# A change to a kernel

A Trainium2 kernel in raw Bass. Each change is traced through the code before it is run; then its result is given, and at the end why.

## The inputs

From the reference program:

~~~python
D_MODEL = 1024
BATCH = 1
SEQ = 512
DEPTH = 2
PLE_DIM = 256
D_FF = 2816
HEAD_DIM = 64
QBLK = 128
NUM_BUCKETS = 32
MAX_DISTANCE = 128
NEG = -1e30
FORCE = 1e6
EPS = 1e-6
NSA_HEADS = 6
NSA_KV_HEADS = 2
NSA_GROUP = NSA_HEADS // NSA_KV_HEADS
CMP_BLOCK = 32
CMP_STRIDE = 16
CMP_HIDDEN = 256
SLC_BLOCK = 64
N_SELECT = 16
WINDOW = 512
DIFF_HEADS = 4
DIFF_QK_DIM = HEAD_DIM // 2
HGRN_HEADS = 6
HGRN_KEY_DIM = 64
HGRN_VAL_DIM = 64
HGRN_CHUNK = 64
NSA_WIDTH = NSA_HEADS * HEAD_DIM
KV_WIDTH = NSA_KV_HEADS * HEAD_DIM
DIFF_WIDTH = DIFF_HEADS * HEAD_DIM
HGRN_WIDTH = HGRN_HEADS * HGRN_VAL_DIM
HGRN_KEY_WIDTH = HGRN_HEADS * HGRN_KEY_DIM
MIX_WIDTH = NSA_WIDTH + DIFF_WIDTH + HGRN_WIDTH
N_BIAS_HEADS = NSA_HEADS + DIFF_HEADS
IN_SIZES = (NSA_WIDTH, KV_WIDTH, KV_WIDTH, KV_WIDTH, KV_WIDTH, KV_WIDTH, KV_WIDTH, NSA_HEADS * 3,
            DIFF_WIDTH, DIFF_WIDTH, DIFF_WIDTH,
            HGRN_KEY_WIDTH, HGRN_KEY_WIDTH, HGRN_WIDTH, HGRN_WIDTH)
~~~

The reference program's inputs, by name, type and shape:

~~~text
x: float32 [1, 512, 1024]
p: float32 [2, 1, 512, 256]
rel_bias: float32 [32, 10]
hgrn_lb_logits: float32 [2, 384]
ffn1_norm: float32 [2, 1024]
ffn1_w_gate: float32 [2, 1024, 2816]
ffn1_w_up: float32 [2, 1024, 2816]
ffn1_w_down: float32 [2, 2816, 1024]
mix_norm: float32 [2, 1024]
w_in: float32 [2, 1024, 3474]
w_out: float32 [2, 1024, 1024]
nsa_q_norm: float32 [2, 64]
nsa_k_norm: float32 [2, 3, 64]
nsa_cmp_pos: float32 [2, 2, 32, 64]
nsa_cmp_w1: float32 [2, 2, 2048, 256]
nsa_cmp_w2: float32 [2, 2, 256, 64]
diff_q_norm: float32 [2, 32]
diff_k_norm: float32 [2, 32]
diff_lambda: float32 [2, 4, 32]
diff_subln: float32 [2, 64]
hgrn_out_norm: float32 [2, 64]
ffn2_norm: float32 [2, 1024]
ffn2_w_gate: float32 [2, 1024, 2816]
ffn2_w_up: float32 [2, 1024, 2816]
ffn2_w_down: float32 [2, 2816, 1024]
ple_norm: float32 [2, 1024]
ple_w_gate: float32 [2, 1024, 1024]
ple_w_proj: float32 [2, 256, 1024]
ple_post_norm: float32 [2, 1024]
~~~

## The kernel

This version passes the check below. Parts that the changes do not touch are left out, as marked.

~~~python
import math
from contextlib import ExitStack
import numpy as np
import concourse.bass as bass
from concourse import mybir
from concourse.alu_op_type import AluOpType as ALU
ACT = mybir.ActivationFunctionType
AX = mybir.AxisListType
F32 = mybir.dt.float32
F32R = mybir.dt.float32r
U32 = mybir.dt.uint32
P = 128
D_MODEL, SEQ, DEPTH, PLE_DIM, D_FF = 1024, 512, 2, 256, 2816
HEAD = 64
# ... lines 15 to 17 left out
NSA_HEADS, NSA_KV, GROUP = 6, 2, 3
# ... lines 19 to 22 left out
DIFF_HEADS, DIFF_QK = 4, 32
HGRN_HEADS = 6
KT = D_MODEL // P
FT = D_FF // P
QT = SEQ // P
THIRDS = ((0, 8), (8, 15), (15, 22))
BIAS_HEADS = NSA_HEADS + DIFF_HEADS
LINE = P + SEQ
WIDE = KT * P
SLOTS = 3
# ... lines 33 to 93 left out
LOADED = (0, 1, 2, 5, 6, 7)
HALVED = 4
LATE_SQUARES = 5
MIXED_AT = {5: (0, 1, 5), 6: (6, 7), 7: (2,)}
SHARED = ((1, 0), (1, 1), (1, 2), (1, 3), (0, 3))
# ... lines 99 to 104 stand in the diff
        if name == "mix":
            for group in "CAB":
                nat = [("nat" + group, c) for c in range(4)] if group in NAT else []
                own = [(tile,) for tile in GROUP_OF[group]]
                order += nat + own if group == "A" else own + nat
# ... lines 110 to 116 stand in the diff
    order += [("ple_gate", dt) for dt in range(KT)]
    return order
CHUNKS = chunk_order()
CHUNK = {key: n for n, key in enumerate(CHUNKS)}
NCHUNKS = len(CHUNKS)
EVERY = [(layer, key) for layer in range(DEPTH) for key in CHUNKS]
# ... lines 123 to 128 stand in the diff
    if key[0].endswith("_down"):
        a, b = THIRDS[key[2]]
        return (b - a) * P
    if key[0] == "wout_early":
        return len(LOADED) * P
# ... lines 134 to 141 left out
class Counts:
    def __init__(self, nc, ctx, known):
        self.nc, self.ctx, self.known, self.layer = nc, ctx, known, 0
        self.sems, self.n, self.seen, self.bank, self.frees, self.slot = {}, {}, {}, {}, {}, {}
# ... lines 146 to 151 left out
    def tick(self, kind, *key, frees=None, layer=None):
        key = (self.layer if layer is None else layer, *key)
        self.n[kind] = self.n.get(kind, 0) + 1
        assert (kind, *key) not in self.seen, (kind, *key)
        self.seen[(kind, *key)] = self.n[kind]
        if frees is not None:
            content = (self.layer, frees)
            assert content not in self.frees, content
            self.frees[content] = (kind, *key)
        return self.sem(kind), 1
    def done(self, kind, *key, layer=None):
        if not self.known:
            return self.sem(kind), 1
        return self.sem(kind), self.known["seen"][(kind, self.layer if layer is None else layer, *key)]
    def freed(self, content, layer=None):
# ... lines 167 to 170 left out
    def facts(self):
        return {"kinds": sorted(k for k in self.sems if k != "any"), "seen": self.seen, "frees": self.frees,
                "bank": self.bank, "slot": self.slot}
def layers(nc, a, known):
    nc.disable_value_cache = True
    ctx = ExitStack()
    with ctx:
        def sem(name):
            return ctx.enter_context(nc.semaphore(name))
        place = {"at": 16512}
        def sb(name, shape, dt=F32):
            size = int(np.prod(shape[1:])) * 4
            t = nc.alloc_sbuf_tensor_at(name, shape, dt, offset=place["at"])
            place["at"] += (size + 63) // 64 * 64
            assert place["at"] <= 229344, (name, place["at"])
            return t
        x = sb("x_res", [P, KT, SEQ])
        xh, xl = sb("xh", [P, KT, SEQ], F32R), sb("xl", [P, KT, SEQ], F32R)
        raw = sb("raw", [P, SLOTS, WIDE])
        wh, wl = sb("wh", [P, SLOTS, WIDE], F32R), sb("wl", [P, SLOTS, WIDE], F32R)
        const = sb("const", [P, NCONST])
        lmask = sb("lmask", [P, 7, P])
        cols, ends = sb("cols", [P, NCOLS]), sb("ends", [P, DEPTH, len(ENDS) * KT])
        small = sb("small", [P, NSMALL])
        rb, acc = sb("rb", [P, SEQ]), sb("acc", [P, SEQ])
        sq = sb("sq", [P, 2, SEQ])
        region = place["at"]
# ... lines 198 to 205 stand in the diff
        pg = sb("pg", [P, 2, SEQ])
        place["at"] = region
        mixed = sb("mixed", [P, KT, SEQ])
        gates = sb("gates", [P, QT, 18])
        z = sb("z", [P, 3, SEQ])
        zs, rn = sq, [sb("rn", [P, SEQ]), acc]
        kc, vc = sb("kc", [P, 2 * CPAD]), sb("vc", [P, P])
        group_a = place["at"]
# ... lines 214 to 217 left out
        biasB_at = place["at"]
# ... lines 219 to 277 left out
        def col(name, k=0, n=1):
            at = COLS[name][0] + k
            if name in ENDS:
                at = ENDS.index(name) * KT + k
                return ends[:, counts.layer, at:at + n]
            return cols[:, at:at + n]
# ... lines 284 to 294 left out
        raw_full = [sem(f"raw_full{b}") for b in range(SLOTS)]
# ... lines 296 to 305 left out
        counts = Counts(nc, ctx, known)
        tick, done, freed = counts.tick, counts.done, counts.freed
        def bank_of(content):
            if not known:
                return main[0]
            which, n = known["bank"][(counts.layer, content)]
            return (main, side)[which][n % 4]
        def turned_places(u, h, bank, a, b):
            if u >= NSA_HEADS:
                return dpT[:, a:b], bank[:, 0:b - a]
            if u >= HALVED:
# ... lines 317 to 322 stand in the diff
            if key[0] in TILES:
                return a["w_in_t"][layer, TILES.index(key[0])]
            if key[0].endswith("_down"):
                lo, hi = THIRDS[key[2]]
                return a[key[0]][layer, key[1], :, lo * P:hi * P]
            if key[0] == "wout_early":
                w = a["wout"][layer, key[1]]
                return bass.AP(w.tensor, w.offset, [[WIDE, P], [LOADED[3] * P, 2], [1, 3 * P]])
# ... lines 331 to 334 left out
        with nc.Block() as block:
            @block.sync
            def _(sp):
# ... lines 338 to 354 left out
                for c, (layer, key) in enumerate(EVERY):
                    if c >= SLOTS:
                        sp.wait_ge(*done(low_half(c - SLOTS), c - SLOTS, layer="all"))
                    to, came = raw[:, c % SLOTS, 0:chunk_width(key)], source(key, layer)
                    if c < 2:
                        to, came = to[:, WIDE // 2:WIDE], came[:, WIDE // 2:WIDE]
                    if key[0].startswith("wout"):
                        to = to.rearrange("p (d c) -> p d c", d=2)
# ... lines 363 to 386 left out
            def _(pool):
                nc.gpsimd.memset(tab[BUCKETS:BUCKETS + 1, :], NEG).then_inc(tab_ready, 1)
                for layer in range(DEPTH):
# ... lines 390 to 396 left out
                    for p in range(3):
                        for lev in range(LEVELS):
# ... lines 399 to 408 left out
                            cut = "p (b two l) -> p b two l"
# ... lines 410 to 423 left out
            def _(pe):
                turn, held = {0: 0, 1: 0, 2: 0}, {}
                def take(content, which=1, at=None):
                    if which == 2:
                        which, at = SHARED[turn[2] % len(SHARED)]
                        turn[2] += 1
                    elif at is None:
                        at = turn[which] % 4
                        turn[which] += 1
                    if (which, at) in held:
                        layer, old = held[which, at]
                        pe.wait_ge(*freed(old, layer=layer))
                    held[which, at] = (counts.layer, content)
                    counts.bank[(counts.layer, content)] = (which, at)
                    return (main, side)[which][at]
                def three(out, lh, ll, rh, rl, start, stop, **kw):
                    nc.tensor.matmul(out, lh, rh, start=start, stop=False, **kw)
                    nc.tensor.matmul(out, lh, rl, start=False, stop=False, **kw)
                    return nc.tensor.matmul(out, ll, rh, start=False, stop=stop, **kw)
# ... lines 443 to 446 left out
                def from_x(key, stage=None, at=None, order=tuple(range(KT)), read=False):
# ... lines 448 to 457 left out
                    mm.then_inc(*tick("product", key))
# ... lines 459 to 469 left out
                def opening_pair(name):
                    keys = [(name + part, 0) for part in ("_gate", "_up")]
                    outs_, weights = [take(key, 0) for key in keys], {}
                    for ks in OPENING:
                        for key, out in zip(keys, outs_):
                            c = CHUNK[key]
                            for k in ks:
                                if counts.layer == 0 and k in (0, KT // 2):
                                    pe.wait_ge(*(done("weights_lo", c, layer="all") if k else done("half_lo", c)))
                                    weights[key] = wh[:, c, :], wl[:, c, :]
                                if key not in weights:
                                    weights[key] = chunk(key)
                                h, l = weights[key]
                                if key == keys[0]:
                                    pe.wait_ge(*done("x_lo", name, k))
                                w = slice(k * P, (k + 1) * P)
# ... lines 486 to 496 stand in the diff
                            sum_squares(name)
                        from_x((name + "_up", ft))
                    for dt in range(KT):
                        out = take((name + "_down", dt), 0)
                        for third, (lo, hi) in enumerate(THIRDS):
                            key = (name + "_down", dt, third)
                            h, l = chunk(key)
                            for f in range(lo, hi):
                                if dt == 0:
                                    pe.wait_ge(*done("h_lo", name, f))
                                fs = slice((f - lo) * P, (f - lo + 1) * P)
                                mm = three(out[:], h[:, fs], l[:, fs], ffh[:, f, :], ffl[:, f, :], f == 0,
                                           f == FT - 1)
                            if third < 2:
                                mm.then_inc(*tick("product", key))
                        mm.then_inc(*tick("product", key))
# ... lines 513 to 542 left out
                def level(p, lev):
# ... lines 544 to 560 left out
                    for n, (to, m, o, s, t, w) in enumerate(parts):
                        for hh in range(2):
                            rows = slice(64 * hh, 64 * hh + 64)
                            first = hf[rows, p, :] if lev < 0 else zv[rows, g % 2, :]
                            second = hq[rows, p, :] if lev < 0 else zv[rows, g % 2, :]
# ... lines 566 to 788 left out
                def out_early(dt, ks=EARLY):
                    if ks[0] == EARLY[0]:
                        which, at = (2, None) if dt % 2 else (0, 1)
# ... lines 792 to 872 left out
                for layer in range(DEPTH):
# ... lines 874 to 880 left out
                    for h2 in range(2):
# ... lines 882 to 884 left out
                        for d in range(4):
# ... lines 886 to 889 left out
                            mm.then_inc(*(tick("product", key) if d == 3 else tick("product", key, d)))
# ... lines 891 to 897 left out
            def _(act):
                at = {"hi": 0, "logs": False}
                def log_tables():
                    if not at["logs"]:
                        nc.scalar.preload_act_table_set("natural_log_exp_and_others")
                        at["logs"] = True
                def split(upto):
# ... lines 905 to 910 stand in the diff
                            before, key = EVERY[c - SLOTS]
                            act.wait_ge(*done("product", key, layer=before))
                        nc.scalar.activation(wh[:, c % SLOTS, 0:n], raw[:, c % SLOTS, 0:n],
                                             ACT.Copy).then_inc(*tick("weights_hi", c, layer="all"))
                        at["hi"] += 1
                def split_x(stage, gain, k):
                    nc.scalar.activation(xh[:, k, :], x[:, k, :], ACT.Identity, bias=0.0,
                                         scale=col(gain, k)).then_inc(*tick("x_hi", stage, k))
                def square(norm, k, operand):
                    n = (counts.layer * len(NORMS) + NORMS.index(norm)) * KT + k
                    if n >= 2:
                        m = n - 2
                        before, m = m // (KT * len(NORMS)), m % (KT * len(NORMS))
                        act.wait_ge(*done("squares_added", NORMS[m // KT], max(m % KT, 1), layer=before))
                    nc.scalar.activation(sq[:, k % 2, :], operand,
                                         ACT.Square).then_inc(*tick("squared", norm, k))
                def factor(name, out):
                    log_tables()
                    act.wait_ge(*done("squares", name))
                    nc.scalar.activation(out, bank_of(("squares", name))[:], ACT.Ln, bias=const_("eps"),
                                         scale=1.0 / D_MODEL).then_inc(
                                             *tick("factor_ln", name, frees=("squares", name)))
                    act.wait_ge(*done("factor_ln", name))
                    nc.scalar.activation(out, out, ACT.Exp, scale=-0.5).then_inc(*tick("factor", name))
# ... lines 935 to 942 left out
                def head_factor(name, width, n=SEQ):
# ... lines 944 to 946 left out
                    out = rn[k % 2][:, 0:n]
                    act.wait_ge(*done(*key))
                    if k >= 2:
                        act.wait_ge(*done(*NORM_READER[norm_order[k - 2]]))
                    nc.scalar.activation(out, bank_of(key)[:, 0:n], ACT.Ln, bias=const_("eps"),
# ... lines 952 to 959 stand in the diff
                            split(c + AHEAD)
# ... lines 961 to 974 stand in the diff
                                line_out, 16)
                        if name == "ffn1" and ft == 1:
                            if counts.layer == 0:
                                act.wait_ge(ends_in[0], 32)
# ... lines 979 to 986 left out
                    for dt in range(KT):
# ... lines 988 to 992 left out
                        if name == "ffn2" and dt == 3:
                            act.wait_ge(emb_in, 16 * (counts.layer + 1))
                            for k in range(2):
                                nc.scalar.activation(embh[:, k, :], emb[:, k, :],
                                                     ACT.Copy).then_inc(*tick("emb_hi", k))
                def project(group, step):
# ... lines 999 to 1012 left out
                    if step == len(names) + 3:
                        act.wait_ge(*done("product", ("nat" + group, 3)))
                        act.wait_ge(*done("factor_turned"))
                        for t in (0, 2):
# ... lines 1017 to 1021 left out
                            nc.scalar.activation(gates[:, t, :], o[:, 384:402], ACT.Copy,
                                                 scale=sm("rt", t)).then_inc(
# ... lines 1024 to 1027 left out
                        nc.scalar.activation(gates[:], gates[:], ACT.Exp,
                                             scale=-1.0).then_inc(*tick("gate_exp"))
                def forget_gate(p):
# ... lines 1031 to 1039 left out
                    nc.scalar.activation(ta[:], ta[:], ACT.Ln,
                                         bias=const_("one")).then_inc(*tick("forget", p, 2))
# ... lines 1042 to 1046 left out
                    nc.scalar.activation(tb[:], tb[:], ACT.Ln,
                                         bias=const_("one")).then_inc(*tick("forget", p, 5))
                    act.wait_ge(*done("log_input", p))
                    nc.scalar.activation(f, f, ACT.Exp).then_inc(*tick("forget", p, 6))
                def decay(g):
# ... lines 1052 to 1062 left out
                    before = {0: tot[0], 2: tot[2]} if lev == 7 else {0: sm("t01", p), 1: tot[1]}
                    behind = {1: 0.0, 3: 0.0} if lev == 7 else {2: 0.0, 3: tot[2]}
                    for t in range(QT):
                        ts = slice(t * P, (t + 1) * P)
                        if t in before:
                            ins = nc.scalar.activation(e[:, ts], c[:, ts], ACT.Exp, bias=before[t],
                                                       scale=-1.0)
                        else:
                            ins = nc.scalar.activation(e[:, ts], c[:, ts], ACT.Exp, bias=behind[t])
                        ins.then_inc(*(tick("decay", p, lev) if t == QT - 1 else tick("decay", p, lev, t)))
                def far_scores(p, lev):
                    parts = ((0, 0, 1), (5, 1, 2)) if lev == 7 else ((1, 0, 2), (3, 2, 4))
                    for hh in range(2):
# ... lines 1076 to 1081 left out
                        for n, (to, lo, hi) in enumerate(parts):
                            nc.scalar.activation(
                                soff[:, hh, to * P:(to + hi - lo) * P], bank_of(key)[:, lo * P:hi * P],
                                ACT.Copy).then_inc(*tick("far_scores", p, lev, hh, n,
                                                         frees=key if n else None))
# ... lines 1087 to 1312 left out
                def first_half(c, half):
                    cut = slice(half * WIDE // 2, (half + 1) * WIDE // 2)
# ... lines 1315 to 1330 left out
                for layer in range(DEPTH):
# ... lines 1332 to 1357 left out
                    for dt in range(KT):
# ... lines 1359 to 1361 left out
                        act.wait_ge(*(done("product", key) if d == 3 else done("product", key, d)))
                        nc.scalar.activation(emby[:, dt, :], bank_of(("ple_out", dt))[:],
                                             ACT.Copy).then_inc(*tick("emb_y", dt, frees=("ple_out", dt)))
# ... lines 1365 to 1371 left out
                    for dt in range(KT):
                        split(CHUNK[("ple_gate", dt)] + AHEAD)
# ... lines 1374 to 1379 left out
                        next_x((KT - 1,))
            @block.vector
            def _(dve):
                at = {"lo": 0}
                def split(upto):
# ... lines 1385 to 1390 stand in the diff
                        n = chunk_width(EVERY[c][1])
                        dve.wait_ge(*done("weights_hi", c, layer="all"))
                        nc.vector.tensor_tensor(wl[:, c % SLOTS, 0:n], raw[:, c % SLOTS, 0:n],
                                                wh[:, c % SLOTS, 0:n], ALU.subtract).then_inc(
                                                    *tick("weights_lo", c, layer="all"))
                        at["lo"] += 1
                def split_x(stage, gain, k):
                    dve.wait_ge(*done("x_hi", stage, k))
                    nc.vector.scalar_tensor_tensor(out=xl[:, k, :], in0=x[:, k, :], scalar=col(gain, k),
                                                   in1=xh[:, k, :], op0=ALU.mult,
                                                   op1=ALU.subtract).then_inc(*tick("x_lo", stage, k))
                def add_square(norm, k):
# ... lines 1403 to 1405 left out
                    if k == 1:
# ... lines 1407 to 1410 left out
                        ins = nc.vector.tensor_tensor(acc[:], sq[:, 0, :], sq[:, 1, :], ALU.add)
                    else:
                        dve.wait_ge(*done("squares_added", norm, k - 1))
                        ins = nc.vector.tensor_tensor(acc[:], acc[:], sq[:, k % 2, :], ALU.add)
                    ins.then_inc(*tick("squares_added", norm, k))
                def link(ins):
                    at["link"] = at.get("link", 0) + 1
                    ins.then_inc(*tick("link", at["link"]))
                    dve.wait_ge(*done("link", at["link"]))
                def small_exponents():
# ... lines 1421 to 1430 left out
                    V.tensor_scalar(sm("gsub"), col("subln"), col("sub0"), None,
                                    ALU.mult).then_inc(*tick("gains", 5))
# ... lines 1433 to 1437 left out
                    V.tensor_reduce(sm("e", 6, 2), l2, AX.X, ALU.add).then_inc(*tick("gains", 7))
                    V.tensor_tensor(sm("e", 0, 3), col("lb", 0, 3), sm("max", 0, 3),
                                    ALU.subtract).then_inc(*tick("gains", 8))
                    V.tensor_tensor(sm("e", 3, 3), col("lb", 3, 3), sm("max", 0, 3),
                                    ALU.subtract).then_inc(*tick("exponents"))
                def small_logarithms():
# ... lines 1444 to 1446 left out
                    V.tensor_scalar(sm("nlam"), sm("nlam"), col("lam0"), None,
                                    ALU.subtract).then_inc(*tick("gains", 9))
                    link(V.tensor_tensor(sm("tot", 0, 3), sm("e", 0, 3), sm("e", 3, 3), ALU.add))
                    link(V.reciprocal(sm("rec", 0, 3), sm("tot", 0, 3)))
                    link(V.tensor_tensor(sm("e", 0, 3), sm("e", 0, 3), sm("rec", 0, 3), ALU.mult))
                    link(V.tensor_tensor(sm("e", 3, 3), sm("e", 3, 3), sm("rec", 0, 3), ALU.mult))
                    link(V.tensor_tensor(sm("lb", 0, 3), sm("e", 0, 3), sm("e", 3, 3), ALU.add))
                    link(V.tensor_tensor(sm("lb", 0, 3), sm("lb", 0, 3), sm("e", 0, 3), ALU.subtract))
                    link(V.tensor_scalar(sm("lb", 0, 3), sm("lb", 0, 3), col("flag"), None, ALU.mult))
                    link(V.tensor_scalar(sm("lb", 3, 3), sm("lb", 0, 3), -1.0, 1.0, ALU.mult, ALU.add))
                    V.tensor_scalar(sm("li", 0, 6), sm("lb", 0, 6), 0.0, NEG, ALU.is_le,
                                    ALU.mult).then_inc(*tick("gains", 10))
                    V.tensor_scalar(sm("lc", 0, 6), sm("lb", 0, 6), 2.0 ** -60, None,
# ... lines 1460 to 1467 stand in the diff
                            dve.wait_ge(*done("product", (name + "_gate", ft)))
                            if ft == 0:
                                dve.wait_ge(*done("factor", name))
                            if ft >= 2:
                                dve.wait_ge(*done("h", name, ft - 2))
                            nc.vector.tensor_tensor(fg[:, ft % 2, :], bank_of((name + "_gate", ft))[:], rb[:],
# ... lines 1474 to 1483 stand in the diff
                            if ft >= 2:
                                dve.wait_ge(*done("h_lo", name, ft - 2))
                            nc.vector.tensor_tensor(fu[:, ft % 2, :], bank_of((name + "_up", ft))[:], rb[:],
                                                    ALU.mult).then_inc(
                                *tick("up_scaled", name, ft, frees=(name + "_up", ft)))
                            dve.wait_ge(*done("up_scaled", name, ft))
# ... lines 1490 to 1495 stand in the diff
                            small_logarithms()
                    for dt in range(KT):
                        for third in range(3):
                            split(CHUNK[(name + "_down", dt, third)] + AHEAD)
                        dve.wait_ge(*done("product", (name + "_down", dt, 2)))
                        nc.vector.scalar_tensor_tensor(out=x[:, dt, :], in0=bank_of((name + "_down", dt))[:],
                                                       scalar=0.5, in1=x[:, dt, :], op0=ALU.mult,
                                                       op1=ALU.add).then_inc(
                            *tick("x_new", name, dt, frees=(name + "_down", dt)))
# ... lines 1505 to 1507 left out
                        if name == "ffn2" and dt == 3:
                            for k in range(2):
                                dve.wait_ge(*done("emb_hi", k))
                                nc.vector.tensor_tensor(embl[:, k, :], emb[:, k, :], embh[:, k, :],
                                                        ALU.subtract).then_inc(*tick("emb_lo", k))
                def scaled(name, out):
                    dve.wait_ge(*done("product", (name,)))
                    nc.vector.tensor_tensor(out, bank_of((name,))[:], rb[:],
                                            ALU.mult).then_inc(*tick("scaled", name, frees=(name,)))
# ... lines 1517 to 1974 left out
NORMS = ["ffn1", "mix", "ffn2", "ple", "post"]
# ... lines 1976 to 1992 left out
        at, n = CONST[name]
# ... lines 1994 to 2032 left out
    cut = dict(zip(names, np.split(w, np.cumsum(widths)[:-1].tolist(), axis=2)))
# ... lines 2034 to 2086 left out
~~~

## The check

Each version is built for the chip and then run in the instruction-level simulator with its race detector on. The run must end, and the outputs must be finite and agree with the reference within bounds. A version can fail by a data race, a semaphore race, a deadlock, NaN or inf, wrong values, a read of memory that it has not written, or a refusal by the build. The simulator fills memory that was never written with NaN and refuses most reads of bytes that still belong to an earlier tile. The race detector takes semaphore waits and drains, with what follows from them, as order. Queue order serves between TensorE's matmuls and transposes, except in the row-tile case below; on another engine it does not order a compute instruction's write after an earlier compute instruction's read, whatever the distance. It also counts as data races, when nothing orders them, two engines on one PSUM bank and 32-partition quadrant, reads included; two matmuls from different row tiles of one tiling mode into one bank and quadrant; and two Pool instructions in which different Q7 cores both read or both write the same 16 partitions, the cores being counted from each operand's start partition. A wait on an engine's compute instruction covers its earlier compute instructions. Most reads of SBUF or PSUM bytes last written under another tensor's name are refused, padding included.

## Change 1, to the kernel above

~~~diff
--- before.py
+++ after.py
@@ -99,6 +99,10 @@
 W1_SLOTS = 3
 W1_LOADS = [len(range(b, 8, W1_SLOTS)) for b in range(W1_SLOTS)]
 CMP_PART_AT = {0: 2, 1: 3, 2: 3, 3: 4, 4: 5, 5: 6, 6: 7, 7: 8}
+FAST_PAIRS = range(2, 8)
+FAST_TILES = range(2 * FAST_PAIRS[0], 2 * FAST_PAIRS[-1] + 2)
+FORMS = 7
+HALF_ITEMS = FORMS + 4
 def chunk_order():
     order = []
     for name in ("ffn1", "mix", "ffn2"):
@@ -110,7 +114,10 @@
             order += [("wout_early", dt) for dt in range(KT)] + [("wout_late", h) for h in range(4)]
             continue
         for ft in range(FT):
-            order += [(name + "_gate", ft), (name + "_up", ft)]
+            if ft not in FAST_TILES:
+                order += [(name + "_gate", ft), (name + "_up", ft)]
+            elif ft % 2 == 0:
+                order += [(name + "_gate", ft), (name + "_gate", ft + 1), (name + "_up", ft), (name + "_up", ft + 1)]
         for dt in range(KT):
             order += [(name + "_down", dt, third) for third in range(3)]
     order += [("ple_proj", h) for h in range(2)]
@@ -123,6 +130,8 @@
 ON_GPSIMD = {(tile,) for tile in GROUP_OF["B"]} | {key for key in CHUNKS if key[0].startswith("wout")}
 def low_half(c):
     return "weights_lo_pool" if EVERY[c][1] in ON_GPSIMD else "weights_lo"
+def is_fast(key):
+    return key[0] in ("ffn1_gate", "ffn1_up", "ffn2_gate", "ffn2_up") and key[1] in FAST_TILES
 def chunk_width(key):
     if key[0].startswith("nat"):
         return 2 * NAT[key[0][3]]
@@ -198,8 +207,16 @@
         place["at"] = region + (P - region) % 2048
         ffh, ffl = sb("ffh", [P, FT, SEQ], F32R), sb("ffl", [P, FT, SEQ], F32R)
         fg, fu = sb("fg", [P, 2, SEQ]), sb("fu", [P, 2, SEQ])
+        emb_at = place["at"]
         embh, embl = sb("embh", [P, 2, SEQ], F32R), sb("embl", [P, 2, SEQ], F32R)
         emb = fg
+        half_x = KT // 2 * SEQ // 2
+        ffh_at, ffl_at = region + (P - region) % 2048, region + (P - region) % 2048 + 4 * FT * SEQ
+        gained = nc.alloc_sbuf_tensor_at("gained", [P, KT, SEQ], F32, offset=ffh_at + 4 * 6 * SEQ)
+        tsum = nc.alloc_sbuf_tensor_at("tsum", [P, 4, KT // 2, SEQ // 2], F32, offset=ffl_at + 4 * 6 * SEQ)
+        th = nc.alloc_sbuf_tensor_at("th", [P, 4, KT // 2, SEQ // 2], F32R, offset=ffh_at + 4 * 14 * SEQ)
+        tl = nc.alloc_sbuf_tensor_at("tl", [P, 4, KT // 2, SEQ // 2], F32R, offset=ffl_at + 4 * 14 * SEQ)
+        late_sums = nc.alloc_sbuf_tensor_at("late_sums", [P, 2, SEQ], F32, offset=emb_at)
         place["at"] = region + (P - region) % 2048
         emby = sb("emby", [P, KT, SEQ])
         rb2 = sb("rb2", [P, SEQ])
@@ -317,6 +334,21 @@
                 return probsT[:, h, a:b], bank[:, 0:b - a]
             to = probsT[:, :, a:b].rearrange("p g (n c) -> p g n c", c=P)[:, :, :, HEAD * h:HEAD * h + HEAD]
             return to, bank[:, 0:b - a].rearrange("p (g n c) -> p g n c", g=NSA_KV, c=HEAD)
+        def ring(name, j, item):
+            first = counts.layer * NCHUNKS + CHUNK[(name + "_gate", FAST_TILES[0])]
+            n = (2 * (first % SLOTS) + HALF_ITEMS * (j - FAST_PAIRS[0]) + item) % (2 * SLOTS)
+            cut = slice((n % 2) * SEQ, (n % 2 + 1) * SEQ)
+            return wh[:, n // 2, cut], wl[:, n // 2, cut]
+        def chunk_no(key):
+            return counts.layer * NCHUNKS + CHUNK[key]
+        def chunk_half(key, half):
+            return raw[:, chunk_no(key) % SLOTS, half * SEQ:(half + 1) * SEQ]
+        def form_source(name, j, f):
+            if f in (0, 1):
+                return chunk_half((name + "_gate", 2 * j), f)
+            if f == 6:
+                return chunk_half((name + "_gate", 2 * j + 1), 1)
+            return {2: sq[:, 1, :], 3: sq[:, 0, :], 4: late_sums[:, 0, :], 5: late_sums[:, 1, :]}[f]
         def slot_of(name):
             return known["slot"][(counts.layer, name)] if known else 0
         def source(key, layer):
@@ -486,11 +518,60 @@
                                 mm = three(out[:], h[:, w], l[:, w], xh[:, k, :], xl[:, k, :], k == 0, k == KT - 1)
                             if k == KT - 1:
                                 mm.then_inc(*tick("product", key))
+                def fast_product(name, j, f, out, rh, rl, start):
+                    h, l = ring(name, j, f)
+                    if f == 6:
+                        pe.wait_ge(*done("weights_lo", chunk_no((name + "_gate", 2 * j + 1)), layer="all"))
+                    else:
+                        pe.wait_ge(*done("form_lo", name, j, f))
+                    for k in range(KT // 2):
+                        w = slice(k * P, (k + 1) * P)
+                        mm = three(out, h[:, w], l[:, w], rh[:, k, :], rl[:, k, :], start and k == 0,
+                                   k == KT // 2 - 1, skip_group_check=True)
+                    if f == 6:
+                        mm.then_inc(*tick("product", (name + "_gate", 2 * j + 1)))
+                    else:
+                        mm.then_inc(*tick("form_used", name, j, f))
+                def fast_gates(name, j):
+                    first, second = slice(0, SEQ // 2), slice(SEQ // 2, SEQ)
+                    low, high = slice(0, KT // 2), slice(KT // 2, KT)
+                    r = take(("R", name, j), 0)
+                    fast_product(name, j, 0, r[:, first], xh[:, low, first], xl[:, low, first], True)
+                    qw = take(("QW", name, j), 0)
+                    fast_product(name, j, 1, qw[:, first], xh[:, high, first], xl[:, high, first], True)
+                    pe.wait_ge(*done("tokens_lo", name, 3))
+                    pe.wait_ge(*done("kept", name, j, "s1"))
+                    fast_product(name, j, 2, r[:, first], th[:, 1], tl[:, 1], False)
+                    fast_product(name, j, 3, qw[:, second], th[:, 0], tl[:, 0], True)
+                    pe.wait_ge(*done("kept", name, j, "u2"))
+                    fast_product(name, j, 4, r[:, first], th[:, 2], tl[:, 2], False)
+                    pe.wait_ge(*done("kept", name, j, "p5"))
+                    fast_product(name, j, 5, qw[:, second], xh[:, high, second], xl[:, high, second], False)
+                    pe.wait_ge(*done("kept", name, j, "u3"))
+                    fast_product(name, j, 6, r[:, first], th[:, 3], tl[:, 3], False)
+                def fast_up(name, ft):
+                    key = (name + "_up", ft)
+                    out = take(key, 0)
+                    pe.wait_ge(*done("up_half_lo", name, ft))
+                    for k in range(KT):
+                        if k == KT // 2:
+                            mm.then_inc(*tick("up_half_used", name, ft))
+                            pe.wait_ge(*done("weights_lo", chunk_no(key), layer="all"))
+                        h, l = ring(name, ft // 2, FORMS + 2 * (ft % 2) + k // (KT // 2))
+                        w = slice(k % (KT // 2) * P, (k % (KT // 2) + 1) * P)
+                        mm = three(out[:], h[:, w], l[:, w], xh[:, k, :], xl[:, k, :], k == 0, k == KT - 1)
+                    mm.then_inc(*tick("product", key))
                 def ffn(name):
                     if name == "ffn1":
                         opening_pair(name)
                     for ft in range(FT):
                         if name == "ffn1" and ft == 0:
+                            continue
+                        if ft in FAST_TILES:
+                            if ft % 2 == 0:
+                                fast_gates(name, ft // 2)
+                                fast_up(name, ft)
+                                fast_up(name, ft + 1)
                             continue
                         from_x((name + "_gate", ft), None if ft else name)
                         if ft == 1:
@@ -905,6 +986,8 @@
                     upto = min(counts.layer * NCHUNKS + upto, len(EVERY) - 1)
                     while at["hi"] <= upto:
                         c = at["hi"]
+                        if is_fast(EVERY[c][1]):
+                            return
                         n = chunk_width(EVERY[c][1])
                         act.wait_ge(raw_full[c % SLOTS], 16 * (c // SLOTS + 1))
                         if c >= SLOTS:
@@ -952,8 +1035,88 @@
                                          scale=1.0 / width).then_inc(*tick("head_ln", name, frees=key))
                     act.wait_ge(*done("head_ln", name))
                     nc.scalar.activation(out, out, ACT.Exp, scale=-0.5).then_inc(*tick("head_factor", name))
+                def item_free(name, j, item):
+                    if item >= 6:
+                        act.wait_ge(*done("form_used", name, j, item - 6))
+                    elif j == FAST_PAIRS[0]:
+                        before, key = EVERY[chunk_no((name + "_gate", 2 * j)) - SLOTS + item // 2]
+                        act.wait_ge(*done("product", key, layer=before))
+                    elif item == 0:
+                        act.wait_ge(*done("form_used", name, j - 1, 5))
+                    elif item == 1:
+                        act.wait_ge(*done("product", (name + "_gate", 2 * j - 1)))
+                    elif item % 2 == 0:
+                        act.wait_ge(*done("up_half_used", name, 2 * j - 2 + (item - 2) // 2))
+                    else:
+                        act.wait_ge(*done("product", (name + "_up", 2 * j - 2 + (item - 2) // 2)))
+                def form_high(name, j, f):
+                    c = chunk_no((name + "_gate", 2 * j + (f == 6)))
+                    if f in (0, 1, 6):
+                        act.wait_ge(raw_full[c % SLOTS], 16 * (c // SLOTS + 1))
+                    elif f == 5:
+                        act.wait_ge(*done("weights_lo", c, layer="all"))
+                    else:
+                        act.wait_ge(*done("form_sum", name, j, f))
+                    item_free(name, j, f)
+                    nc.scalar.activation(ring(name, j, f)[0], form_source(name, j, f),
+                                         ACT.Copy).then_inc(*tick("form_hi", name, j, f))
+                def up_high(name, ft, half):
+                    c = chunk_no((name + "_up", ft))
+                    item = FORMS + 2 * (ft % 2) + half
+                    act.wait_ge(raw_full[c % SLOTS], 16 * (c // SLOTS + 1))
+                    item_free(name, ft // 2, item)
+                    nc.scalar.activation(ring(name, ft // 2, item)[0], chunk_half((name + "_up", ft), half),
+                                         ACT.Copy).then_inc(*tick("up_hi", name, ft, half))
+                def keep_part(name, j, which, f, bank, cut, to):
+                    act.wait_ge(*done("form_used", name, j, f))
+                    nc.scalar.activation(to, bank_of((bank, name, j))[:, cut], ACT.Copy).then_inc(
+                        *tick("kept", name, j, which))
+                def gate_silu(name, ft):
+                    act.wait_ge(*done("gate_scaled", name, ft))
+                    nc.scalar.activation(fg[:, ft % 2, :], fg[:, ft % 2, :],
+                                         ACT.Silu).then_inc(*tick("gate_silu", name, ft))
+                def hidden_high(name, ft):
+                    act.wait_ge(*done("h", name, ft))
+                    nc.scalar.activation(ffh[:, ft, :], fu[:, ft % 2, :], ACT.Copy).then_inc(*tick("h_hi", name, ft))
+                def fast_pair(name, j):
+                    first, second = slice(0, SEQ // 2), slice(SEQ // 2, SEQ)
+                    after = CHUNK[(name + "_up", 2 * j + 1)] + 1
+                    more = j + 1 in FAST_PAIRS
+                    form_high(name, j, 4)
+                    form_high(name, j, 5)
+                    keep_part(name, j, "s1", 0, "R", first, fg[:, 0, first])
+                    form_high(name, j, 6)
+                    hidden_high(name, 2 * j - 1)
+                    up_high(name, 2 * j, 0)
+                    keep_part(name, j, "u2", 2, "R", first, fg[:, 0, second])
+                    up_high(name, 2 * j, 1)
+                    keep_part(name, j, "p5", 3, "QW", second, fg[:, 1, second])
+                    up_high(name, 2 * j + 1, 0)
+                    keep_part(name, j, "u3", 4, "R", first, fg[:, 1, first])
+                    up_high(name, 2 * j + 1, 1)
+                    gate_silu(name, 2 * j)
+                    if more:
+                        form_high(name, j + 1, 0)
+                        form_high(name, j + 1, 1)
+                    else:
+                        at["hi"] = counts.layer * NCHUNKS + after
+                        split(after)
+                    gate_silu(name, 2 * j + 1)
+                    if more:
+                        form_high(name, j + 1, 2)
+                        form_high(name, j + 1, 3)
+                    else:
+                        split(after + 1)
+                    hidden_high(name, 2 * j)
+                def tokens_high(name, n):
+                    act.wait_ge(*done("tokens_sum", name, n))
+                    nc.scalar.activation(th[:, n], tsum[:, n], ACT.Copy).then_inc(*tick("tokens_hi", name, n))
                 def ffn(name, nxt, gain):
                     for ft in range(FT + 1):
+                        if ft in FAST_TILES:
+                            if ft % 2 == 0:
+                                fast_pair(name, ft // 2)
+                            continue
                         at["logs"] = at["logs"] and ft == 0
                         if ft < FT:
                             c = CHUNK[(name + "_gate", ft)]
@@ -961,14 +1124,23 @@
                             if ft == 0:
                                 split(c + 2 + AHEAD)
                                 factor(name, rb[:])
-                            act.wait_ge(*done("gate_scaled", name, ft))
-                            nc.scalar.activation(fg[:, ft % 2, :], fg[:, ft % 2, :],
-                                                 ACT.Silu).then_inc(*tick("gate_silu", name, ft))
+                            if ft == 3:
+                                form_high(name, 2, 0)
+                                form_high(name, 2, 1)
+                            gate_silu(name, ft)
                             split(c + 1 + AHEAD)
+                            if ft == 3:
+                                form_high(name, 2, 2)
+                                form_high(name, 2, 3)
                         if ft:
-                            act.wait_ge(*done("h", name, ft - 1))
-                            nc.scalar.activation(ffh[:, ft - 1, :], fu[:, (ft - 1) % 2, :],
-                                                 ACT.Copy).then_inc(*tick("h_hi", name, ft - 1))
+                            hidden_high(name, ft - 1)
+                        if ft == 1:
+                            for k in range(KT):
+                                nc.scalar.activation(gained[:, k, :], x[:, k, :], ACT.Identity, bias=0.0,
+                                                     scale=col(name, k)).then_inc(*tick("gained", name, k))
+                        if ft == 3:
+                            for n in (1, 0, 2, 3):
+                                tokens_high(name, n)
                         if name == "ffn1" and ft == 2 and counts.layer == 0:
                             act.wait_ge(line_kept, 16)
                             act.dma_start(lines, line_once[:, None, :].broadcast_to([BIAS_HEADS, P, LINE])).then_inc(
@@ -1385,6 +1557,8 @@
                     upto = min(counts.layer * NCHUNKS + upto, len(EVERY) - 1)
                     while at["lo"] <= upto:
                         c = at["lo"]
+                        if is_fast(EVERY[c][1]):
+                            return
                         if low_half(c) != "weights_lo":
                             at["lo"] += 1
                             continue
@@ -1460,8 +1634,125 @@
                                     ALU.max).then_inc(*tick("logarithm_of"))
                     dve.wait_ge(*done("logarithms"))
                     link(V.tensor_tensor(sm("ab", 0, 6), sm("lc", 0, 6), sm("li", 0, 6), ALU.add))
+                def form_sum(name, j, f):
+                    one, two = (name + "_gate", 2 * j), (name + "_gate", 2 * j + 1)
+                    out = form_source(name, j, f)
+                    if f == 3:
+                        for key in (one, two):
+                            c = chunk_no(key)
+                            dve.wait_ge(raw_full[c % SLOTS], 16 * (c // SLOTS + 1))
+                        ins = nc.vector.tensor_tensor(out, chunk_half(two, 0), chunk_half(two, 1), ALU.add)
+                    elif f == 2:
+                        dve.wait_ge(*done("form_sum", name, j, 3))
+                        ins = nc.vector.tensor_tensor(out, form_source(name, j, 3), chunk_half(one, 0), ALU.subtract)
+                    elif f == 4:
+                        ins = nc.vector.tensor_tensor(out, chunk_half(one, 0), chunk_half(two, 0), ALU.subtract)
+                    else:
+                        dve.wait_ge(*done("form_sum", name, j, 2))
+                        ins = nc.vector.tensor_tensor(out, chunk_half(one, 1), form_source(name, j, 2), ALU.subtract)
+                    ins.then_inc(*(tick("weights_lo", chunk_no(one), layer="all") if f == 5
+                                   else tick("form_sum", name, j, f)))
+                def form_low(name, j, f):
+                    dve.wait_ge(*done("form_hi", name, j, f))
+                    high, low = ring(name, j, f)
+                    nc.vector.tensor_tensor(low, form_source(name, j, f), high, ALU.subtract).then_inc(
+                        *(tick("weights_lo", chunk_no((name + "_gate", 2 * j + 1)), layer="all") if f == 6
+                          else tick("form_lo", name, j, f)))
+                def up_low(name, ft, half):
+                    dve.wait_ge(*done("up_hi", name, ft, half))
+                    key = (name + "_up", ft)
+                    high, low = ring(name, ft // 2, FORMS + 2 * (ft % 2) + half)
+                    nc.vector.tensor_tensor(low, chunk_half(key, half), high, ALU.subtract).then_inc(
+                        *(tick("weights_lo", chunk_no(key), layer="all") if half else tick("up_half_lo", name, ft)))
+                def hidden_low(name, f):
+                    dve.wait_ge(*done("h_hi", name, f))
+                    nc.vector.tensor_tensor(ffl[:, f, :], fu[:, f % 2, :], ffh[:, f, :],
+                                            ALU.subtract).then_inc(*tick("h_lo", name, f))
+                def hidden_made(name, ft):
+                    dve.wait_ge(*done("product", (name + "_up", ft)))
+                    dve.wait_ge(*done("h_lo", name, ft - 2))
+                    nc.vector.tensor_tensor(fu[:, ft % 2, :], bank_of((name + "_up", ft))[:], rb[:], ALU.mult).then_inc(
+                        *tick("up_scaled", name, ft, frees=(name + "_up", ft)))
+                    dve.wait_ge(*done("up_scaled", name, ft))
+                    dve.wait_ge(*done("gate_silu", name, ft))
+                    nc.vector.tensor_tensor(fu[:, ft % 2, :], fu[:, ft % 2, :], fg[:, ft % 2, :],
+                                            ALU.mult).then_inc(*tick("h", name, ft))
+                def fast_pair(name, j):
+                    V = nc.vector
+                    first, second = slice(0, SEQ // 2), slice(SEQ // 2, SEQ)
+                    after = CHUNK[(name + "_up", 2 * j + 1)] + 1
+                    more = j + 1 in FAST_PAIRS
+                    r, qw = bank_of(("R", name, j)), bank_of(("QW", name, j))
+                    form_low(name, j, 4)
+                    form_low(name, j, 5)
+                    hidden_low(name, 2 * j - 2)
+                    form_low(name, j, 6)
+                    up_low(name, 2 * j, 0)
+                    dve.wait_ge(*done("form_used", name, j, 1))
+                    dve.wait_ge(*done("kept", name, j, "s1"))
+                    V.tensor_tensor(fg[:, 0, first], qw[:, first], fg[:, 0, first],
+                                    ALU.add).then_inc(*tick("gate_part", name, j, 0))
+                    hidden_low(name, 2 * j - 1)
+                    up_low(name, 2 * j, 1)
+                    up_low(name, 2 * j + 1, 0)
+                    up_low(name, 2 * j + 1, 1)
+                    dve.wait_ge(*done("kept", name, j, "u3"))
+                    V.tensor_tensor(fg[:, 1, second], fg[:, 1, first], fg[:, 1, second],
+                                    ALU.add).then_inc(*tick("gate_part", name, j, 3))
+                    if more:
+                        form_sum(name, j + 1, 3)
+                        form_sum(name, j + 1, 2)
+                    dve.wait_ge(*done("form_used", name, j, 5))
+                    V.tensor_tensor(fg[:, 0, second], qw[:, second], fg[:, 0, second],
+                                    ALU.add).then_inc(*tick("gate_part", name, j, 1, frees=("QW", name, j)))
+                    dve.wait_ge(*done("gate_part", name, j, 1))
+                    V.tensor_tensor(fg[:, 0, :], fg[:, 0, :], rb[:], ALU.mult).then_inc(*tick("gate_scaled", name, 2 * j))
+                    if more:
+                        form_low(name, j + 1, 0)
+                    else:
+                        at["lo"] = counts.layer * NCHUNKS + after
+                        split(after)
+                    V.tensor_tensor(fg[:, 1, second], fg[:, 1, second], rb[:, second],
+                                    ALU.mult).then_inc(*tick("gate_part", name, j, 4))
+                    dve.wait_ge(*done("product", (name + "_gate", 2 * j + 1)))
+                    V.tensor_tensor(fg[:, 1, first], r[:, first], rb[:, first],
+                                    ALU.mult).then_inc(*tick("gate_scaled", name, 2 * j + 1, frees=("R", name, j)))
+                    if more:
+                        form_low(name, j + 1, 1)
+                        form_low(name, j + 1, 2)
+                    else:
+                        split(after + 1)
+                    hidden_made(name, 2 * j)
+                    if more:
+                        form_low(name, j + 1, 3)
+                        form_sum(name, j + 1, 4)
+                        form_sum(name, j + 1, 5)
+                    hidden_made(name, 2 * j + 1)
+                def token_sums(name):
+                    V = nc.vector
+                    first, second = slice(0, SEQ // 2), slice(SEQ // 2, SEQ)
+                    low, high = slice(0, KT // 2), slice(KT // 2, KT)
+                    dve.wait_ge(*done("gained", name, KT - 1))
+                    V.tensor_tensor(tsum[:, 0], gained[:, low, second], gained[:, low, first],
+                                    ALU.subtract).then_inc(*tick("tokens_sum", name, 0))
+                    V.tensor_tensor(tsum[:, 2], gained[:, high, second], gained[:, low, second],
+                                    ALU.subtract).then_inc(*tick("tokens_sum", name, 2))
+                    dve.wait_ge(*done("tokens_sum", name, 0))
+                    V.tensor_tensor(tsum[:, 1], gained[:, high, second], tsum[:, 0],
+                                    ALU.subtract).then_inc(*tick("tokens_sum", name, 1))
+                    dve.wait_ge(*done("tokens_sum", name, 1))
+                    V.tensor_tensor(tsum[:, 3], gained[:, high, first], tsum[:, 1],
+                                    ALU.subtract).then_inc(*tick("tokens_sum", name, 3))
+                def tokens_low(name, n):
+                    dve.wait_ge(*done("tokens_hi", name, n))
+                    nc.vector.tensor_tensor(tl[:, n], tsum[:, n], th[:, n],
+                                            ALU.subtract).then_inc(*tick("tokens_lo", name, n))
                 def ffn(name, nxt, gain):
                     for ft in range(FT + 2):
+                        if ft in FAST_TILES:
+                            if ft % 2 == 0:
+                                fast_pair(name, ft // 2)
+                            continue
                         c = CHUNK[(name + "_gate", min(ft, FT - 1))]
                         if ft < FT:
                             split(c + AHEAD + 2 * (ft == 0))
@@ -1474,10 +1765,10 @@
                                                     ALU.mult).then_inc(
                                 *tick("gate_scaled", name, ft, frees=(name + "_gate", ft)))
                         if ft >= 2:
-                            f = ft - 2
-                            dve.wait_ge(*done("h_hi", name, f))
-                            nc.vector.tensor_tensor(ffl[:, f, :], fu[:, f % 2, :], ffh[:, f, :],
-                                                    ALU.subtract).then_inc(*tick("h_lo", name, f))
+                            hidden_low(name, ft - 2)
+                        if ft == 3:
+                            form_low(name, 2, 0)
+                            form_low(name, 2, 1)
                         if ft < FT:
                             split(c + 1 + AHEAD)
                             dve.wait_ge(*done("product", (name + "_up", ft)))
@@ -1490,6 +1781,19 @@
                             dve.wait_ge(*done("gate_silu", name, ft))
                             nc.vector.tensor_tensor(fu[:, ft % 2, :], fu[:, ft % 2, :], fg[:, ft % 2, :],
                                                     ALU.mult).then_inc(*tick("h", name, ft))
+                        if ft == 2:
+                            token_sums(name)
+                            form_sum(name, 2, 3)
+                            form_sum(name, 2, 2)
+                        if ft == 3:
+                            for n in (1, 0):
+                                tokens_low(name, n)
+                            form_low(name, 2, 2)
+                            form_low(name, 2, 3)
+                            form_sum(name, 2, 4)
+                            form_sum(name, 2, 5)
+                            for n in (2, 3):
+                                tokens_low(name, n)
                         if name == "ffn1" and ft == 0:
                             small_exponents()
                         if name == "ffn1" and ft == 1:
~~~

### Trace

1. Hunks in order.
- Constants: `FAST_PAIRS` = 2..7, `FAST_TILES` = 4..15, `FORMS` 7, `HALF_ITEMS` 11.
- `chunk_order`: for fast tiles the order becomes gate, gate, up, up.
- `is_fast` helper.
- Allocation: `gained`, `tsum`, `th`, `tl` alias `ffh`/`ffl`; `late_sums` aliases `embh`.
- `ring`, `chunk_half`, `form_source`: six half-slots of `wh`/`wl`, with `sq` and `late_sums` as sources.
- PE: `fast_product`, `fast_gates`, `fast_up`; PSUM contents R and QW from `main`.
- ACT: `split` stops at fast chunks; new `form_high`, `up_high`, `keep_part`, `fast_pair`, `gained`, `tokens_high`.
- DVE: `split` stops; new `form_sum`, `form_low`, `up_low`, `fast_pair`, `token_sums`; `hidden_low` factored out.

2. Aliases. An `ffh` tile is 2048 bytes per partition. `gained` has 8*512*4 = 16384 bytes at tile 6, so it covers `ffh` 6..13. `th` has 4*4*256*4 = 16384 bytes and covers `ffh` 14..21. `tsum` covers `ffl` 6..13 and `tl` covers `ffl` 14..21. No space is added. `th` is last read in pair 7 by form 6. ACT writes `ffh[14]` at the end of `fast_pair(7)` after `h` 14, which follows `product` up 14 and so follows form 6 in PE order. `ffh[6]` is written after `h` 6, later on DVE than `token_sums`. Each tile is rewritten under `ffh`/`ffl` before the down matmuls read it. These aliases close.

3. Ring slots. Let G4 be chunk c0 with s = c0 % 3. Then up 2 is c0-3 (slot s), gate 3 is slot s+1, and up 3 is slot s+2. Items 0 and 1 of j=2 take n = 2s and 2s+1, which is slot s. `item_free` waits `product` of `EVERY[c0-3+item//2]`, the correct holder. For j=3, item 0 has n offset 11, so it reuses offset 5, form 5 of pair 2, and the wait is `form_used(j-1, 5)`. Items 1..5 reuse items 6..10 as coded. After pair 7 the last item has offset 55+10 = 65, mod 6 = 5. Chunk c0+24 (slot s) reuses offsets 60 and 61, forms 5 and 6 of pair 7. `split` waits `product` of c-3 = gate 15, which form 6 ticks. Slot s+1 holds offsets 62 and 63 (up 14) and slot s+2 holds 64 and 65 (up 15). All match.

4. Does `item_free` cover item 6 and the up halves? For `item >= 6` it waits `form_used(item-6)`, items 6..10 against forms 0..4. All of these are ticked, and key f=6 is never requested.

5. PSUM arithmetic. R accumulates P1, then +P6 (kept u2), +P7 (kept u3), +form 6. QW gets `start` on `first` (form 1) and again on `second` (form 3). The Trainium skill page "PSUM — Partial Sum Buffer" states that a first matmul clears the bank's bits and leaves the data. So `qw[:, first]` stays readable, and form 5 adds onto form 3, whose bits are set. The final R is U3 plus form 6 with `th[3]` = B21 - T2, which is U3 - P4, the Winograd C21. `fg[0, second]` = U2 + P5 + P3, with form 5 = A12 - S2, which is C12. The values are consistent.

6. Bank QW, PE against DVE. DVE reads `qw[:, first]` in `gate_part` 0 after `form_used` 1 and `kept s1`. PE writes `qw[:, second]` in forms 3 and 5, the same bank on all quadrants. Does anything order them?
- PE form 3 waits only `form_lo(j, 3)`, which DVE ticks in the previous pair, earlier than `gate_part` 0. PE never waits `gate_part`.
- For DVE to run after form 3, one of its earlier waits would have to imply it. The waits just before are `form_low(6)` on `form_hi` 6, whose ACT wait is `form_used` 0, and `up_low(2j, 0)` on `up_hi(2j, 0)`, item 7, whose wait is `form_used` 1.
- ACT order is `keep s1`, `form_high 6`, `hidden_high`, `up_high(2j,0)`, `keep u2` (waits form 2). At `up_high(2j,0)` ACT knows only form 1. `hidden_high(2j-1)` waits `h`, from the previous pair.
- So `gate_part` 0 is ordered after form 1 only.

7. The other direction: is form 3 ordered after `gate_part` 0? The PE waits between form 1 and form 3 are `tokens_lo` 3 (at ft == 3), `kept s1`, `form_lo` 2 and `form_lo` 3. All of these DVE ticks precede `fast_pair(j)` in DVE's program. `kept s1` is an ACT tick whose earlier ACT waits are `form_sum` 4 and `weights_lo` of form sum 5, also earlier on DVE. Nothing orders form 3's twelve matmuls into `qw[:, 256:512]` against DVE's read of `qw[:, 0:256]`. The same PSUM page says disjoint columns of one bank and quadrant still collide, and the check counts two engines on one bank and quadrant as a race. This first arises at layer 0, ffn1, j = 2.

8. Further accesses to QW. ACT's `keep p5` reads `qw[:, second]` after `form_used` 3. Before it ACT waits on PE ticks, raw loads and DVE ticks (`form_sum` 4, `weights_lo` of form sum 5, `h`); the loads wait `weights_lo` of gate 2j+1 (form low 6) and earlier, all before `gate_part` 0. So the ACT read against the DVE read is also unordered. Form 5 waits `form_lo` 5, ticked before `gate_part` 0, and `kept p5`, so it is unordered too. That makes three conflicts with one DVE instruction. The bodies of `bank_of` and `take` give QW a single `main` bank.

9. Earlier candidates.
- `gained` is written at ft == 1 on ACT over `ffh` 6..13. In layer 0 ffn1 there are no earlier readers on the printed lines. It reads `x`, which ACT's `split_x` already read. The opening waits are left out.
- `form_sum(2, 3)` writes `sq[:, 0]` at ft == 2. The last DVE read of `sq` in `add_square` is covered if DVE waited on something downstream. `gate_scaled` 0 waits `factor`, which waits `squares`, whose PE lines are left out.
- `form_sum(2, 3)` waits `raw_full` for G5 = c0+1, which needs `weights_lo` of gate 3. DVE splits ahead by `AHEAD`, whose value is not printed. With `split(c + 1 + AHEAD)` at ft == 2 reaching up 2 + `AHEAD`, any value of 1 or more covers gate 3, so there is no deadlock from this wait.

10. Deadlock within a pair. PE form 2 needs `kept s1`; ACT reaches it after `form_high` 4 and 5, whose j=2 wait is `product` up 3, earlier on PE. `up_high(2j,0)` needs the load of up 2j, released by form sum 5's `weights_lo` tick. `up_high(2j+1,0)` needs form low 6. Both come earlier on DVE. At ft == 3 ACT runs `tokens_high` after `form_high` 2 and 3, and DVE's `tokens_low` follows `h` 3. No cycle appears.

11. Weighing. Aliasing, ring reuse and arithmetic close. The read `V.tensor_tensor(fg[:, 0, first], qw[:, first], ...)` has no wait chain to or from form 3, `keep p5` or form 5 on the same bank, and this lack of order holds on every schedule. The forecast is a data race reported as a PSUM bank conflict on QW in the first fast pair.

Verdict before the run: it fails with a data race (chance of passing: 8 in 100).

### Result

The version failed with a data race.

~~~text
PsumBankConflict: PSUM bank conflict (core 0): DVE READ(main1) and the earlier PE WRITE(main1) both use PSUM bank 1, partitions 0-31, and nothing orders them: the earlier instruction is PE instruction #239 and engine DVE is only synchronized with PE instructions through #221.
Prior Instruction I-1486 :  PE Matmult out=[dt.float32@main1_set+256:[[512, 128], [1, 256]]] in=[dt.float32r@th_71_set+256:[[4096, 128], [1, 256]], dt.float32r@wl_54_set+640:[[3072, 128], [1, 128]]] start_tensor_calc=False stop_tensor_calc=False tile_size=(128, 128) tile_position=(0, 0) 
Current Instruction I-18752 : DVE TensorTensor wait:S[kept]>=1 out=[dt.float32@fg_65_set:[[1024, 128], [1, 256]]] in=[dt.float32@main1_set:[[512, 128], [1, 256]], dt.float32@fg_65_set:[[1024, 128], [1, 256]]] op=AluOpType.add  update:S[gate_part]++1
~~~

## Trying a fix

Steps 6 and 7 found it: the unordered pair is `gate_part` 0 reading `qw[:, first]` and form 3 writing `main1_set+256`, PE #239, with DVE synchronized through #221. Form 3 needs a PE wait on `gate_part` 0, which also orders step 8's `keep p5` and form 5.

~~~diff
--- before.py
+++ after.py
@@ -543,4 +543,5 @@
                     pe.wait_ge(*done("kept", name, j, "s1"))
                     fast_product(name, j, 2, r[:, first], th[:, 1], tl[:, 1], False)
+                    pe.wait_ge(*done("gate_part", name, j, 0))
                     fast_product(name, j, 3, qw[:, second], th[:, 0], tl[:, 0], True)
                     pe.wait_ge(*done("kept", name, j, "u2"))
~~~

Form 3 now follows the DVE read; `keep p5` follows `form_used` 3, and form 5 follows both. No cycle shows: before `gate_part` 0, DVE and ACT need only forms 0 and 1 of this pair and earlier work. `gate_part` 3 waits for `kept` u3, after the new wait, so the count is safe. R alternates through `kept` waits. The main risk is a hidden second fault where early `gained` or `late_sums` writes meet left-out readers of that region. Chance of passing: 77 in 100.

The patched version passed the check.

The pass confirms that the PE wait closes the reported pair with no deadlock, and it brings out none of the second faults that the forecast feared; nothing was run on a chip. It cures the fault. Form 3 can no longer overlap `gate_part` 0 or the DVE work in front of it, such as `form_low` 6 and `up_low(name, 2 * j, 0)`. A separate bank for forms 3 and 5 would leave that overlap possible.

## Why change 1 failed

The rule that decides the case is in the Trainium skill, "PSUM — Partial Sum Buffer", and in the check: two engines unordered on one bank and quadrant conflict even at disjoint columns. By that page an overlap on a chip ends in status 1004 with mostly wrong reads (not run).

Before the change each gate product filled its own bank, read after `product` and reused by `take` only after `freed`.

The trace in hindsight. Steps 6 and 7 decided it; the message confirms pair and place.

False steps:
- Step 6, "PE never waits `gate_part`": `take` waits `freed(old)`, and `gate_part` 1 frees QW; that orders only the bank's next use.
- Step 10, up 2j "released by form sum 5's": a load waits chunk c − 3, here up 2j−1. "`up_high(2j+1,0)` needs form low 6": it needs gate 2j, form sum 5. The step's conclusion, no cycle, stands.
- Step 8, loads wait "gate 2j+1 (form low 6)": the latest is up 2j−1; the finding stands.

Step 9 rested on left-out lines (opening waits, `squares`, `AHEAD`); the patched version, unchanged there, settles those doubts in the simulator, as for aliases and ring.

To carry over. When a change packs two matmul results into column halves of one PSUM bank, list every PE write and every ACT or DVE read or write of that bank and find a wait chain between each pair on different engines that share a 32-partition quadrant; disjoint columns do not separate them.
